# A change to a kernel

A Trainium2 kernel in raw Bass. Each change is traced through the code before it is run; then its result is given, and at the end why.

## The inputs

From the reference program:

~~~python
D_MODEL = 1024
BATCH = 1
SEQ = 256
DEPTH = 2
N_HEADS = 16
HEAD_DIM = D_MODEL // N_HEADS
ROPE_DIM = HEAD_DIM // 4
ROPE_THETA = 500000.0
NSA_KV_HEADS = 4
NSA_GROUP = N_HEADS // NSA_KV_HEADS
CMP_BLOCK = 32
CMP_STRIDE = 16
CMP_HIDDEN = 256
SEL_BLOCK = 64
SEL_TOPK = 16
WINDOW = 512
NSA_Q_CHUNK = 128
NSA_Q_DIM = N_HEADS * HEAD_DIM
NSA_KV_DIM = NSA_KV_HEADS * HEAD_DIM
NSA_IN = NSA_Q_DIM + 6 * NSA_KV_DIM + 3 * N_HEADS
MOBA_BLOCK = 256
MOBA_TOPK = 3
MOBA_Q_CHUNK = 64
D_FF = -(-8 * D_MODEL // (3 * 256)) * 256
ALPHA = (2 * DEPTH) ** 0.25
BETA = (8 * DEPTH) ** -0.25
N_NSA = (DEPTH + 1) // 2
N_MOBA = DEPTH // 2
LN_EPS = 1e-5
LARGE = 1e30
kernel_name = 'hybrid_nsa_moba_deepnorm'
~~~

The reference program's inputs, by name, type and shape:

~~~text
x: float32 [1, 256, 1024]
positions: int32 [1, 256]
nsa_w_in: float32 [1, 1024, 2608]
nsa_w_o: float32 [1, 1024, 1024]
nsa_ck_pos: float32 [1, 32, 64]
nsa_ck_w1: float32 [1, 2048, 256]
nsa_ck_w2: float32 [1, 256, 64]
nsa_cv_pos: float32 [1, 32, 64]
nsa_cv_w1: float32 [1, 2048, 256]
nsa_cv_w2: float32 [1, 256, 64]
moba_w_in: float32 [1, 1024, 3072]
moba_w_o: float32 [1, 1024, 1024]
ffn_wg: float32 [2, 1024, 2816]
ffn_wu: float32 [2, 1024, 2816]
ffn_wd: float32 [2, 2816, 1024]
ln1_g: float32 [2, 1024]
ln1_b: float32 [2, 1024]
ln2_g: float32 [2, 1024]
ln2_b: float32 [2, 1024]
~~~

## The kernel

This version passes the check below. Parts that the changes do not touch are left out, as marked.

~~~python
import math
from contextlib import ExitStack
import numpy as np
import concourse.bass as bass
from concourse import mybir
S = 256
D = 1024
HD = 64
NH = 16
KV = 4
HALF = 2
P = 128
KT = D // P
FF = 2816
FC = 256
NFC = FF // FC
CB = 32
CS = 16
NCMP = (S - CB) // CS + 1
HID = 256
ROPE = HD // 4
THETA = 500000.0
ALPHA = (2 * 2) ** 0.25
EPS = 1e-5
SCALE = HD ** -0.5
NEG = -1e30
UNIT = 2048
SLOTS = 3
NSA_CHUNKS = 5
MOBA_CHUNKS = 6
U_NSA = 0
U_WO0 = U_NSA + 2 * NSA_CHUNKS
U_FF0 = U_WO0 + 4
U_MOBA = U_FF0 + 3 * NFC
U_WO1 = U_MOBA + 2 * MOBA_CHUNKS
U_FF1 = U_WO1 + 4
UNITS = U_FF1 + 3 * NFC
NSA_JOBS = 16
MOBA_JOBS = 8
JOBS = NSA_JOBS + MOBA_JOBS
def build(nc, x_rows, x_cols, stream, w_gates, w1, w2, cpos, positions, norms, out):
# ... lines 42 to 45 left out
    ALU = mybir.AluOpType
    ACT = mybir.ActivationFunctionType
    AX = mybir.AxisListType
    with ExitStack() as ctx:
        def sb(name, shape, dt=f32):
            return ctx.enter_context(nc.sbuf_tensor(name, shape, dt))
        def sem(name):
            return ctx.enter_context(nc.semaphore(name))
        raw = sb("raw", [P, SLOTS, UNIT])
        w_hi = sb("w_hi", [P, SLOTS, UNIT], f32r)
        w_lo = sb("w_lo", [P, SLOTS, UNIT], f32r)
# ... lines 57 to 70 left out
        e_cmp = arena[:, 7168:7680].rearrange("p (h n c) -> p h n c", h=HALF, c=16)
# ... lines 72 to 74 left out
        h_hi = sb("h_hi", [P, HALF, 2, P], f32r)
        h_lo = sb("h_lo", [P, HALF, 2, P], f32r)
        last_hi = sb("last_hi", [P, HALF, 2, P], f32r)
        last_lo = sb("last_lo", [P, HALF, 2, P], f32r)
# ... lines 79 to 81 left out
        w2k_sb = sb("w2k_sb", [P, 2, 2, HD])
        w2v_sb = sb("w2v_sb", [P, 2, HD])
        wg_raw = sb("wg_raw", [P, KT, 48])
        wg_hi = sb("wg_hi", [P, KT, 48], f32r)
        wg_lo = sb("wg_lo", [P, KT, 48], f32r)
        cpos_sb = sb("cpos_sb", [P, 2, CS])
        kcz = sb("kcz", [P, KV, 2, 16])
        vcz = blocks_mem[:, 0:1024].rearrange("p (b n d) -> p b n d", b=2, d=HD)
        cmp_stat = sb("cmp_stat", [P, 4, HALF * NH])
# ... lines 91 to 94 left out
        pos_i = sb("pos_i", [P, HALF], i32)
# ... lines 96 to 113 left out
        ps = ctx.enter_context(nc.psum_tensor("ps", [P, 8, 512], f32))
        raw_in = [sem(f"raw_in{s}") for s in range(SLOTS)]
        hi_ready = sem("hi_ready")
        lo_ready = sem("lo_ready")
        w_used = sem("w_used")
        xT_in = [sem(f"xT_in{q}") for q in range(4)]
        first_in = sem("first_in")
        first_hi = sem("first_hi")
        first_lo = sem("first_lo")
        warm = sem("warm")
        x_in = sem("x_in")
        small_in = sem("small_in")
        w1_in = sem("w1_in")
# ... lines 127 to 129 left out
        a_lo_ready = sem("a_lo_ready")
# ... lines 131 to 148 left out
        s_cmp_ready = sem("s_cmp_ready")
# ... lines 150 to 168 left out
        h_hi_ready = sem("h_hi_ready")
        h_lo_ready = sem("h_lo_ready")
# ... lines 171 to 179 left out
        SMALL = 6
        A_X, A_O0, A_N0, A_N1, A_O1 = 4, 12, 16, 20, 28
        KC, VC, Q0, Q1, KS, KW, MQ0, MQ1, MK0, MK1 = range(10)
        X_QUARTERS = ((0, 0), (1, 0), (0, 1), (1, 1))
        def nsa_job(i):
            t, branch = i // 2, i % 2
            s = branch * KV + t // 2
            return t, s, (128 * s + 64, 128 * s), branch == 0, branch == 1
        def moba_job(i):
            return i, i, (192 * i, 192 * i + 64), True, True
        NSA = dict(jobs=NSA_JOBS, job=nsa_job, j0=0, a0=A_X, u=U_WO0)
        MOBA = dict(jobs=MOBA_JOBS, job=moba_job, j0=NSA_JOBS, a0=A_N1, u=U_WO1)
        MOBA_BANKS = [0, 2, 0, 2, 6, 6]
        SUM_BANK = [0, 4, 0, 4]
        acc_flat = ps[:, :, :].rearrange("p b n -> p (b n)")
        x_cols_raw = twice[:, :, :, :, :].rearrange("p h g t d -> p h (g t d)")
        def x_quarter(of, q):
            half, part = X_QUARTERS[q]
            return of[:, half, 512 * part:512 * (part + 1)]
# ... lines 199 to 201 left out
        hT_ps = ps[:, 2, :].rearrange("p (h t r) -> p h t r", h=HALF, t=2)
        def out_ps(t):
            return ps[:, 6 + t % 2, 0:S].rearrange("p (h r) -> p h r", h=HALF)
        win_ps = ps[:, 2:4, :].rearrange("p b (t r) -> p (b t) r", r=S)
        def set_target(k, lo, hi):
            if k in (Q0, Q1, MQ0, MQ1):
                i = k % 2 if k >= MQ0 else k - Q0
                return qT[lo:hi, 4 * i:4 * i + 4, :]
            i = (k - KS) if k < MQ0 else k - MK0
            return kz[lo:hi, 4 * i:4 * i + 4, lo // HD, :]
        @block.sync
        def _(sp):
            def load_x(q):
                sp.dma_start(x_quarter(x_cols_raw, q), x_quarter(x_cols, q)).then_inc(xT_in[q], 16)
            load_x(0)
            sp.dma_start(raw[:, 0, 0:UNIT // 2], stream[0, :, 0:UNIT // 2]).then_inc(first_in, 16)
            load_x(1)
            sp.dma_start(raw[:, 0, UNIT // 2:UNIT], stream[0, :, UNIT // 2:UNIT]).then_inc(raw_in[0], 16)
            load_x(2)
            load_x(3)
            for s in range(1, SLOTS):
                sp.dma_start(raw[:, s, :], stream[s]).then_inc(raw_in[s], 16)
                if s == 1:
                    sp.dma_start(pos_i[:, :], positions).then_inc(small_in, 16)
                    sp.dma_start(wg_raw[:, :, :], w_gates).then_inc(small_in, 16)
                    sp.dma_start(cpos_sb[:, :, :], cpos).then_inc(small_in, 16)
                    sp.dma_start(w2k_sb[:, :, 0, :], w2[:, 0, :, :]).then_inc(small_in, 16)
                    sp.dma_start(w2k_sb[:, :, 1, :], w2[:, 0, :, :]).then_inc(small_in, 16)
                    sp.dma_start(w2v_sb[:, :, :], w2[:, 1, :, :]).then_inc(small_in, 16)
            with sp.Fori(1, UNITS // SLOTS) as t:
                for s in range(SLOTS):
                    sp.wait_ge(lo_ready, (t - 1) * SLOTS + s + 1)
                    unit = stream[bass.ds(t * SLOTS + s, 1), :, :].rearrange("a p n -> (a p) n")
                    sp.dma_start(raw[:, s, :], unit).then_inc(raw_in[s], 16)
            for part in range(4):
                sp.wait_ge(x_ready, 12 + part + 1)
                half, at = part // 2, slice(512 * (part % 2), 512 * (part % 2 + 1))
                sp.dma_start(out[half, :, at], x[:, half, at]).then_inc(stored, 16)
            sp.wait_ge(stored, 16 * 4)
        @block.gpsimd
        def _(gp):
            steps = [0]
            def link(ins):
                steps[0] += 1
                ins.then_inc(g_step, 1)
                gp.wait_ge(g_step, steps[0])
            nc.gpsimd.memset(minus_half[:, :], -0.5).then_inc(warm, 1)
            freqs = np.power(np.float32(THETA), -np.arange(0, ROPE, 2, dtype=np.float32) / np.float32(ROPE))
            for j in range(ROPE // 2):
                nc.gpsimd.memset(inv[:, j:j + 1], float(freqs[j]))
                nc.gpsimd.memset(inv[:, 8 + j:9 + j], float(freqs[j]))
            nc.gpsimd.memset(phase[:, :, 0:8], 0.0)
            nc.gpsimd.memset(phase[:, 0, 8:16], 0.25)
            nc.gpsimd.memset(phase[:, 1, 8:16], math.pi / 2)
            nc.gpsimd.memset(row_ok[:, :], 1.0)
            nc.gpsimd.memset(own_head[:, :], 1.0)
            nc.gpsimd.memset(causal[:, :, :], 0.0)
            nc.gpsimd.memset(cmp_mask[:, :, :], 0.0)
            nc.gpsimd.memset(hidT[:, :, :, :, :], 0.0)
            nc.gpsimd.memset(kcz[:, :, :, :], 0.0)
            nc.gpsimd.memset(ident_b[:, :], 0.0)
            link(nc.gpsimd.memset(ident[:, :], 0.0))
            for m in (ident, ident_b):
                nc.gpsimd.affine_select(out=m[:, :], in_=m[:, :], compare_op=ALU.not_equal, fill=1.0, base=0,
                                        pattern=[[-1, P]], channel_multiplier=1)
            nc.gpsimd.affine_select(out=causal[:, :, :], in_=causal[:, :, :], compare_op=ALU.is_ge, fill=NEG,
                                    base=0, pattern=[[0, 2], [-1, P]], channel_multiplier=1)
            nc.gpsimd.affine_select(out=cmp_mask[:, :, :], in_=cmp_mask[:, :, :], compare_op=ALU.is_ge, fill=NEG,
                                    base=1 - CB, pattern=[[P, HALF], [-CS, 16]], channel_multiplier=1)
            nc.gpsimd.affine_select(out=row_ok[:, :], in_=row_ok[:, :], compare_op=ALU.is_ge, fill=0.0,
                                    base=1 - CB, pattern=[[P, HALF]], channel_multiplier=1)
            link(nc.gpsimd.affine_select(out=own_head[:, :], in_=own_head[:, :], compare_op=ALU.is_ge, fill=0.0,
                                         base=0, pattern=[[-16, 8]], channel_multiplier=1))
            nc.gpsimd.affine_select(out=own_head[:, :], in_=own_head[:, :], compare_op=ALU.is_ge, fill=0.0,
                                    base=15, pattern=[[16, 8]], channel_multiplier=-1).then_inc(consts, 1)
            nc.gpsimd.memset(kz[:, :, :, :], 0.0).then_inc(consts, 1)
            def load_gain(l):
                gp.dma_start(gain[:, 0, :], norms[l, 0:1, :].to_broadcast([P, D])).then_inc(gain_in, 16)
                gp.dma_start(gain[:, 1, :], norms[l, 1:2, :].to_broadcast([P, D])).then_inc(gain_in, 16)
            def roots(l):
                for half in range(HALF):
                    gp.wait_ge(var_ready, 2 * l + half + 1)
                    link(nc.gpsimd.tensor_scalar(var_eps[:, l, half:half + 1], mean_var[:, l, half, 1:2],
                                                 1.0, EPS, ALU.mult, ALU.add))
                    nc.gpsimd.tensor_tensor(rstd[:, l, half:half + 1], var_eps[:, l, half:half + 1],
                                            minus_half[:, :], ALU.pow).then_inc(rstd_ready, 1)
                if l < 3:
                    gp.wait_ge(x_ready, 4 * (l + 1))
                    load_gain(l + 1)
            load_gain(0)
            gp.wait_ge(hid_done, 1)
            nc.gpsimd.memset(values, 0.0).then_inc(v_zero, 1)
            roots(0)
            gp.wait_ge(pv_done, NSA_JOBS)
            nc.gpsimd.memset(values, 0.0).then_inc(v_zero, 1)
            roots(1)
            roots(2)
            roots(3)
        @block.scalar
        def _(act):
            units = [0]
            def copy(dst, src, scale=1.0):
                return nc.scalar.activation(dst, src, ACT.Copy, scale=scale)
            def round_unit(s, arrived, used):
                act.wait_ge(raw_in[s], arrived)
                if used is not None:
                    act.wait_ge(w_used, used)
                copy(w_hi[:, s, :], raw[:, s, :]).then_inc(hi_ready, 1)
            def round_to(end):
                for u in range(units[0], end):
                    round_unit(u % SLOTS, 16 * (u // SLOTS + 1), u - SLOTS + 1 if u >= SLOTS else None)
                units[0] = max(units[0], end)
            def write_twice(b, lo, hi):
                for t in range(2):
                    last = copy(twice[:, :, lo:hi, t, :],
                                rows[:, b, :, HD * lo:HD * hi].rearrange("p h (g d) -> p h g d", d=HD))
                return last
            def copy_set(k):
                act.wait_ge(turned, k + 1)
                if k == Q0:
                    act.wait_ge(consts, 2)
                copy(set_target(k, 0, HD), (win_ps if k == KW else set_ps)[0:HD]).then_inc(set_a, 1)
            act.wait_ge(warm, 1)
            copy(cmp_stat[:, 3, 0:1], minus_half[:, :])
            def x_hi(q):
                act.wait_ge(xT_in[q], 16)
                copy(x_quarter(a_hi_flat, q), x_quarter(x_cols_raw, q)).then_inc(a_hi_ready, 1)
            x_hi(0)
            act.wait_ge(first_in, 16)
            copy(w_hi[:, 0, 0:UNIT // 2], raw[:, 0, 0:UNIT // 2]).then_inc(first_hi, 1)
            x_hi(1)
            act.wait_ge(raw_in[0], 16)
            copy(w_hi[:, 0, UNIT // 2:UNIT], raw[:, 0, UNIT // 2:UNIT]).then_inc(hi_ready, 1)
            units[0] = 1
            x_hi(2)
            x_hi(3)
            round_to(2)
            act.wait_ge(angles_ready, 1)
            nc.scalar.activation(ang[:, 2], ang[:, 1], ACT.Sin).then_inc(sincos_ready, 1)
            round_to(3)
            def load_w1(piece):
                at = slice(CS // 2 * (piece % 2), CS // 2 * (piece % 2 + 1))
                act.dma_start(w1_sb[:, piece // 2, at], w1[:, piece // 2, at]).then_inc(w1_in, 16)
            load_w1(0)
            act.wait_ge(small_in, 16 * SMALL)
            copy(wg_hi[:, :, :], wg_raw[:, :, :]).then_inc(wg_hi_ready, 1)
            round_to(4)
            load_w1(1)
            act.wait_ge(w_used, 2)
            copy(rows[:, 0, :, :], ps[:, 0:2, :]).then_inc(evac, 1)
            round_to(5)
            load_w1(2)
            act.wait_ge(evac, 1)
            act.wait_ge(a_lo_ready, A_X)
            write_twice(0, 4, 8)
            act.wait_ge(roped, 1)
            write_twice(0, 0, 4).then_inc(twice_ready, 1)
            round_to(6)
            load_w1(3)
            act.wait_ge(w_used, 4)
            copy(rows[:, 1, :, :], ps[:, 2:4, :], SCALE).then_inc(evac, 1)
            round_to(8)
            act.wait_ge(w_used, 6)
            copy(rows[:, 0, :, :], ps[:, 0:2, :], SCALE).then_inc(evac, 1)
            copy_set(Q0)
            round_to(9)
# ... lines 368 to 375 left out
            round_to(10)
            act.wait_ge(w_used, 8)
            copy(rows[:, 1, :, :], ps[:, 2:4, :]).then_inc(evac, 1)
            copy_set(Q1)
            act.wait_ge(roped, 4)
# ... lines 381 to 385 left out
            round_to(11)
            act.wait_ge(s_cmp_ready, 1)
            nc.scalar.activation(e_cmp[:, :, :, :], e_cmp[:, :, :, :], ACT.Exp).then_inc(e_cmp_ready, 1)
            round_to(12)
            act.wait_ge(e_cmpT_done, 1)
            copy(e_cmpT, ps[:, 0, :].rearrange("p (b h r) -> p b h r", b=2, h=HALF)).then_inc(e_cmpT_ready, 1)
            copy_set(KS)
            copy_set(KW)
            act.dma_start(x[:, :, :], x_rows).then_inc(x_in, 16)
            round_to(U_WO0 + 2)
            def attend(jobs, job, j0, a0, u, evacuate_values):
                def exp(i):
                    b = i % 2
                    act.wait_ge(max_ready, j0 + i + 1)
                    if i >= 2:
                        act.wait_ge(pT_done, j0 + i - 1)
                    for half in range(HALF):
                        keys = P * (half + 1)
                        for h in range(2):
                            at = 2 * P * half + h * keys
                            last = nc.scalar.activation(probs[:, b, at:at + keys],
                                                        ps[:, 2 - 2 * half + b, h * keys:(h + 1) * keys], ACT.Exp,
                                                        bias=neg_max[:, j0 + i, half, h:h + 1],
                                                        accum_out=sums[:, j0 + i, half, h:h + 1])
                    last.then_inc(p_ready, 1)
                def outputs_hi(i):
                    act.wait_ge(pv_done, j0 + i + 1)
                    t = job(i)[0]
                    copy(a_hi[:, :, t, :], out_ps(t)).then_inc(a_hi_ready, 1)
                exp(0)
                exp(1)
                round_to(u + 2)
                evacuate_values()
                for i in range(jobs):
                    if i >= 2 and job(i - 2)[4]:
                        outputs_hi(i - 2)
                    if i == jobs - 2:
                        round_to(u + 3)
                    act.wait_ge(pT_done, j0 + i + 1)
                    if i >= 2:
                        act.wait_ge(pv_done, j0 + i - 1)
                    copy(probsT[:, i % 2, 0:512], ps[:, 4, :]).then_inc(pT_ready_a, 1)
                    if i + 2 < jobs:
                        exp(i + 2)
                round_to(u + 4)
                for i in range(jobs - 2, jobs):
                    if job(i)[4]:
                        outputs_hi(i)
            def norm_hi(l, u):
                round_to(u + 2)
                for half in range(HALF):
                    for part in range(2):
                        act.wait_ge(xT_done, 4 * l + 2 * half + part + 1)
                        copy(a_hi[:, half, 4 * part:4 * part + 4, :],
                             ps[:, 4 - SUM_BANK[l] + 2 * half + part, :].rearrange("p (k r) -> p k r", k=4)
                             ).then_inc(a_hi_ready, 1)
                    if half == 0:
                        round_to(u + 3)
            def ffn(u0, c0):
                last_chunk = NFC - 1
                def silu_of(c, whole):
                    act.wait_ge(w_used, whole)
                    nc.scalar.activation(silu[:, :, :], ps[:, 0:2, 0:FC], ACT.Silu).then_inc(silu_ready, 1)
                def hidden_hi(c):
                    act.wait_ge(hT_done, c0 + c + 1)
                    copy(last_hi[:, :, :, :] if c is last_chunk else h_hi[:, :, :, :], hT_ps).then_inc(h_hi_ready, 1)
                def round_in(c, j):
                    round_unit((u0 + j) % SLOTS, ((u0 + j) // SLOTS + 1) * 16 + c * 16, 3 * c + (u0 + j - 2))
                act.wait_ge(first_sums, u0 // U_FF1 + 1)
                nc.scalar.activation(silu[:, 0, :], ps[:, 0, 0:FC], ACT.Silu).then_inc(first_silu, 1)
                act.wait_ge(w_used, u0 + 2)
                nc.scalar.activation(silu[:, 1, :], ps[:, 1, 0:FC], ACT.Silu).then_inc(silu_ready, 1)
                round_to(u0 + 4)
                hidden_hi(0)
                round_to(u0 + 5)
                with act.Fori(1, NFC - 1) as c:
                    round_in(c, 2)
                    silu_of(c, 3 * c + (u0 + 1))
                    round_in(c, 3)
                    hidden_hi(c)
                    round_in(c, 4)
                units[0] = u0 + 3 * (NFC - 1) + 2
                c = last_chunk
                round_to(u0 + 3 * c + 3)
                silu_of(c, u0 + 3 * c + 1)
                hidden_hi(c)
                round_to(min(UNITS, u0 + 3 * c + 5))
            def nsa_values():
                act.wait_ge(w_used, U_WO0)
                act.wait_ge(v_zero, 1)
                copy(values[:, :, 0:1024].rearrange("p h (n t d) -> p h n t d", t=2, d=HD)[:, :, :, 1, :],
                     ps[:, 6:8, :].rearrange("p h (n d) -> p h n d", d=HD)).then_inc(evac, 1)
            def moba_values(n):
                act.wait_ge(w_used, U_MOBA + 2 * (4 + n) + 2)
                tiles = values[:, :, 768 * n:768 * (n + 1)].rearrange("p h (t c) -> p h t c", c=192)
                sums_of = ps[:, 6:8, :].rearrange("p h (t j d) -> p h t j d", j=2, d=HD)
                for j in range(2):
                    last = copy(tiles[:, :, :, 128 * j:128 * j + HD], sums_of[:, :, :, j, :])
                last.then_inc(evac, 1)
# ... lines 485 to 488 left out
            for n in range(MOBA_CHUNKS - 1):
                if 2 <= n:
                    copy_set(MQ0 + n - 2)
                round_to(min(U_MOBA + 2 * n + 4, U_WO1))
                act.wait_ge(w_used, U_MOBA + 2 * n + 2)
                b = n % 2
                if n in (2, 3):
                    act.wait_ge(turned, MQ0 + n - 1)
                if n < 4:
                    copy(rows[:, b, :, :], ps[:, 2 * b:2 * b + 2, :], SCALE if n < 2 else 1.0).then_inc(evac, 1)
                else:
                    act.wait_ge(v_zero, 2)
# ... lines 501 to 508 left out
        def _(dve):
            steps = [0]
            units = [0]
            def link(ins):
                steps[0] += 1
                ins.then_inc(v_step, 1)
                dve.wait_ge(v_step, steps[0])
            def step(ins):
                steps[0] += 1
                ins.then_inc(v_step, 1)
                return steps[0]
            def minus(dst, a, b):
                return nc.vector.tensor_tensor(dst, a, b, ALU.subtract)
            def rest_of_unit(s, rounded):
                dve.wait_ge(hi_ready, rounded)
                minus(w_lo[:, s, :], raw[:, s, :], w_hi[:, s, :].bitcast(f32)).then_inc(lo_ready, 1)
            def rest_to(end):
                for u in range(units[0], end):
                    rest_of_unit(u % SLOTS, u + 1)
                units[0] = max(units[0], end)
            def rotate(b, chunks, count, heads):
                dve.wait_ge(evac, chunks)
                r = rows[:, b, :, 0:heads * HD].rearrange("p h (n d) -> p h n d", d=HD)
                t, u = turn[:, 0, :, 0:heads, :], turn[:, 1, :, 0:heads, :]
                def wide(table, lo, hi):
                    return table[:, :, lo:hi].unsqueeze(2).to_broadcast([P, HALF, heads, hi - lo])
                nc.vector.tensor_tensor(t, r[:, :, :, 0:16], wide(cos2, 0, 16), ALU.mult)
                nc.vector.tensor_tensor(u[:, :, :, 0:8], r[:, :, :, 8:16], wide(sin2, 0, 8), ALU.mult)
                link(nc.vector.tensor_tensor(u[:, :, :, 8:16], r[:, :, :, 0:8], wide(sin2, 8, 16), ALU.mult))
                nc.vector.tensor_tensor(r[:, :, :, 0:16], t, u, ALU.add).then_inc(roped, 1)
                dve.wait_ge(roped, count)
            def copy_set(k):
                dve.wait_ge(turned, k + 1)
                nc.vector.tensor_copy(set_target(k, HD, P), (win_ps if k == KW else set_ps)[HD:P]).then_inc(set_v, 1)
            def x_lo(q):
                dve.wait_ge(a_hi_ready, q + 1)
                minus(x_quarter(a_lo_flat, q), x_quarter(x_cols_raw, q),
                      x_quarter(a_hi_flat, q).bitcast(f32)).then_inc(a_lo_ready, 1)
            def first_rest(part, rounded):
                at = slice(UNIT // 2 * part, UNIT // 2 * (part + 1))
                dve.wait_ge(rounded, 1)
                return minus(w_lo[:, 0, at], raw[:, 0, at], w_hi[:, 0, at].bitcast(f32))
            x_lo(0)
            first_rest(0, first_hi).then_inc(first_lo, 1)
            x_lo(1)
            first_rest(1, hi_ready).then_inc(lo_ready, 1)
            units[0] = 1
            x_lo(2)
            x_lo(3)
            rest_to(2)
            dve.wait_ge(small_in, 16 * SMALL)
            dve.wait_ge(consts, 1)
            link(nc.vector.tensor_copy(pos_f[:, :], pos_i[:, :]))
            link(nc.vector.tensor_tensor(ang[:, 0], pos_f[:, :].unsqueeze(2).to_broadcast([P, HALF, 16]),
                                         inv[:, :].unsqueeze(1).to_broadcast([P, HALF, 16]), ALU.mult))
            link(nc.vector.scalar_tensor_tensor(ang[:, 1], ang[:, 0], 1.0 / (2 * math.pi),
                                                phase[:, 0:1, :].to_broadcast([P, HALF, 16]), ALU.mult, ALU.add))
            ROUND = 1.5 * 2.0 ** 23
# ... lines 567 to 574 left out
            LIMIT = 3.1415925
            nc.vector.tensor_scalar(ang[:, 1], ang[:, 0], LIMIT, -LIMIT, ALU.min, ALU.max).then_inc(angles_ready, 1)
            rest_to(3)
            dve.wait_ge(wg_hi_ready, 1)
            minus(wg_lo[:, :, :], wg_raw[:, :, :], wg_hi[:, :, :].bitcast(f32)).then_inc(wg_lo_ready, 1)
            dve.wait_ge(sincos_ready, 1)
            nc.vector.tensor_copy(cos2[:, :, 0:8], ang[:, 2, :, 8:16])
# ... lines 582 to 619 left out
            last.then_inc(kv_cmp_ready, 1)
            dve.wait_ge(s_cmp_done, 1)
            link(nc.vector.tensor_tensor(
                e_cmp[:, :, :, :], ps[:, 1, :].rearrange("p (h n c) -> p h n c", h=HALF, c=16),
                cmp_mask[:, :, :].unsqueeze(2).to_broadcast([P, HALF, NH, 16]), ALU.add))
            link(nc.vector.tensor_reduce(cmp_stat[:, 0, :].rearrange("p (h n) -> p h n", h=HALF), e_cmp, AX.X, ALU.max))
            minus(e_cmp, e_cmp, cmp_stat[:, 0, :].rearrange("p (h n) -> p h n", h=HALF).unsqueeze(3).to_broadcast([P, HALF, NH, 16])).then_inc(s_cmp_ready, 1)
            rest_to(11)
            dve.wait_ge(e_cmp_ready, 1)
            link(nc.vector.tensor_reduce(cmp_stat[:, 1, :].rearrange("p (h n) -> p h n", h=HALF), e_cmp, AX.X, ALU.add))
            link(nc.vector.reciprocal(cmp_stat[:, 2, :], cmp_stat[:, 1, :]))
            dve.wait_ge(gates_ready, 1)
            by_head = cmp_stat[:, 2:4, :].rearrange("p s (h n) -> p s h n", h=HALF)
# ... lines 633 to 640 left out
            def attend(jobs, job, j0, a0, u):
                def row_maxima(i):
                    b = i % 2
                    dve.wait_ge(s_ready, j0 + i + 1)
                    for half in range(HALF):
                        keys = P * (half + 1)
                        last = nc.vector.tensor_reduce(
                            neg_max[:, j0 + i, half, :],
                            ps[:, 2 - 2 * half + b, 0:2 * keys].rearrange("p (h k) -> p h k", h=2), AX.X, ALU.max, negate=True)
                    last.then_inc(max_ready, 1)
                def scale_probs(i):
                    dve.wait_ge(p_ready, j0 + i + 1)
                    link(nc.vector.reciprocal(coef[:, j0 + i, :, :], sums[:, j0 + i, :, :]))
                    if j0 == 0:
                        t, branch = i // 2, i % 2
                        link(nc.vector.tensor_tensor(coef[:, i, :, :], coef[:, i, :, :],
                                                     gates[:, :, 2 * t:2 * t + 2, 1 + branch], ALU.mult))
                    for half in range(HALF):
                        keys = P * (half + 1)
                        for h in range(2):
                            at = slice(2 * P * half + h * keys, 2 * P * half + (h + 1) * keys)
                            last = nc.vector.tensor_scalar(probs[:, i % 2, at], probs[:, i % 2, at],
                                                           coef[:, j0 + i, half, h:h + 1], None, ALU.mult)
                    last.then_inc(p_scaled, 1)
                def outputs_lo(i):
                    t = job(i)[0]
                    dve.wait_ge(a_hi_ready, a0 + t + 1)
                    minus(a_lo[:, :, t, :], out_ps(t), a_hi[:, :, t, :].bitcast(f32)).then_inc(a_lo_ready, 1)
                row_maxima(0)
                row_maxima(1)
                scale_probs(0)
                rest_to(u + 2)
                for i in range(jobs):
                    if i >= 2 and job(i - 2)[4]:
                        outputs_lo(i - 2)
                    if i + 2 < jobs:
                        row_maxima(i + 2)
                    dve.wait_ge(pT_done, j0 + i + 1)
                    if i >= 2:
                        dve.wait_ge(pv_done, j0 + i - 1)
                    nc.vector.tensor_copy(probsT[:, i % 2, 512:768], ps[:, 5, 0:256]).then_inc(pT_ready_v, 1)
                    if i + 1 < jobs:
                        scale_probs(i + 1)
                    if i == jobs - 2:
                        rest_to(u + 3)
                rest_to(u + 4)
                for i in range(jobs - 2, jobs):
                    if job(i)[4]:
                        outputs_lo(i)
            def norm(l, u, a0):
                def quarter_sums(half, part):
                    if half == 1 and (part == 1 or l % 2 == 0):
                        dve.wait_ge(w_used, u - 1 + part)
                    else:
                        dve.wait_ge(sums_done, 5 * (l // 2) + 2 * (l % 2) + 2 * half + part + 1)
                def add_residual(half, part):
                    at = slice(512 * part, 512 * (part + 1))
                    quarter_sums(half, part)
                    return step(nc.vector.scalar_tensor_tensor(x[:, half, at], x[:, half, at], ALPHA,
                                                               ps[:, SUM_BANK[l] + 2 * half + part, :], ALU.mult, ALU.add))
                def quarter_statistics(half, part):
                    dve.wait_ge(v_step, add_residual(half, part))
                    return step(nc.vector.bn_stats(bn[:, part, :], x[:, half, 512 * part:512 * (part + 1)]))
                def last_quarter_statistics(half):
                    dve.wait_ge(v_step, quarter_statistics(half, 1))
                    nc.vector.bn_aggr(mean_var[:, l, half, :], bn[:, :, :].rearrange("p a b -> p (a b)")).then_inc(var_ready, 1)
                    dve.wait_ge(var_ready, 2 * l + half + 1)
                def finish(half):
                    for part in range(2):
                        at = slice(512 * part, 512 * (part + 1))
                        last = step(nc.vector.scalar_tensor_tensor(x[:, half, at], x[:, half, at], mean_var[:, l, half, 0:1],
                                                                   gain[:, 0, at], ALU.subtract, ALU.mult))
                    dve.wait_ge(rstd_ready, 2 * l + half + 1)
                    dve.wait_ge(v_step, last)
                    for part in range(2):
                        at = slice(512 * part, 512 * (part + 1))
                        nc.vector.scalar_tensor_tensor(x[:, half, at], x[:, half, at], rstd[:, l, half:half + 1],
                                                       gain[:, 1, at], ALU.mult, ALU.add).then_inc(x_ready, 1)
                def columns_lo(half, part):
                    dve.wait_ge(a_hi_ready, a0 + 2 * half + part + 1)
                    minus(a_lo[:, half, 4 * part:4 * part + 4, :],
                          ps[:, 4 - SUM_BANK[l] + 2 * half + part, :].rearrange("p (k r) -> p k r", k=4),
                          a_hi[:, half, 4 * part:4 * part + 4, :].bitcast(f32)).then_inc(a_lo_ready, 1)
                dve.wait_ge(gain_in, 32 * (l + 1))
                if l == 0:
                    dve.wait_ge(x_in, 16)
                quarter_statistics(0, 0)
                last_quarter_statistics(0)
                finish(0)
                if l < 3:
                    rest_to(u + 1)
                quarter_statistics(1, 0)
                if l < 3:
                    columns_lo(0, 0)
                    columns_lo(0, 1)
                    rest_to(u + 2)
                last_quarter_statistics(1)
                finish(1)
                if l < 3:
                    columns_lo(1, 0)
                    columns_lo(1, 1)
            def ffn(u0, c0):
                last_chunk = NFC - 1
                def hidden(c):
                    dve.wait_ge(silu_ready, c0 + c + 1)
                    nc.vector.tensor_tensor(h_rows[:, :, :], silu[:, :, :], ps[:, 0:2, FC:2 * FC],
                                            ALU.mult).then_inc(h_ready, 1)
                def hidden_lo(c):
                    dve.wait_ge(h_hi_ready, c0 + c + 1)
                    hi, lo = (last_hi[:, :, :, :], last_lo[:, :, :, :]) if c is last_chunk else (h_hi[:, :, :, :], h_lo[:, :, :, :])
                    minus(lo, hT_ps, hi.bitcast(f32)).then_inc(h_lo_ready, 1)
                def rest_in(c, j):
                    rest_of_unit((u0 + j) % SLOTS, 3 * c + (u0 + j + 1))
                dve.wait_ge(first_silu, u0 // U_FF1 + 1)
                nc.vector.tensor_tensor(h_rows[:, 0, :], silu[:, 0, :], ps[:, 0, FC:2 * FC], ALU.mult).then_inc(first_h, 1)
                dve.wait_ge(silu_ready, c0 + 1)
                nc.vector.tensor_tensor(h_rows[:, 1, :], silu[:, 1, :], ps[:, 1, FC:2 * FC], ALU.mult).then_inc(h_ready, 1)
                rest_to(u0 + 4)
                hidden_lo(0)
                rest_to(u0 + 5)
                with dve.Fori(1, NFC - 1) as c:
                    rest_in(c, 2)
                    hidden(c)
                    rest_in(c, 3)
                    hidden_lo(c)
                    rest_in(c, 4)
                units[0] = u0 + 3 * (NFC - 1) + 2
                c = last_chunk
                rest_to(u0 + 3 * c + 3)
                hidden(c)
                hidden_lo(c)
                rest_to(min(UNITS, u0 + 3 * c + 4))
            attend(**NSA)
            norm(0, U_FF0, A_O0)
            rest_to(U_FF0 + 3)
            ffn(U_FF0, 0)
            rest_to(U_MOBA + 1)
# ... lines 778 to 794 left out
        def _(pe):
            def product(dst, hi, lo, m_hi, m_lo, start, stop):
                nc.tensor.matmul(dst, hi, m_hi, start=start, stop=False)
                nc.tensor.matmul(dst, hi, m_lo, start=False, stop=False)
                return nc.tensor.matmul(dst, lo, m_hi, start=False, stop=stop)
            def rows_by_weights(u, unit, half, bank, tiles=range(4)):
                s = u % SLOTS
                for k in tiles:
                    at = slice(512 * k, 512 * (k + 1))
                    kt = 4 * unit + k
                    last = product(ps[:, bank, :], a_hi[:, half, kt, :], a_lo[:, half, kt, :],
                                   w_hi[:, s, at], w_lo[:, s, at], start=kt == 0, stop=kt == KT - 1)
                return last
            def chunk(u, banks, count=None, last_use=True):
                for unit in range(2):
                    pe.wait_ge(lo_ready, (u if count is None else count) + unit + 1)
                    for half in range(HALF):
                        last = rows_by_weights(u + unit, unit, half, banks[half])
                    last.then_inc(w_used, 1)
            def values_product(u, unit, halves):
                pe.wait_ge(lo_ready, u + unit + 1)
                for half in halves:
                    last = rows_by_weights(u + unit, unit, half, 6 + half)
                if 1 in halves:
                    last.then_inc(w_used, 1)
            def turn_x(l, half):
                for part in range(2):
                    pe.wait_ge(x_ready, 4 * l + 2 * half + part + 1)
                    for k in range(4 * part, 4 * part + 4):
                        at = 512 * (4 - SUM_BANK[l]) + 1024 * half + P * k
                        last = nc.tensor.transpose(acc_flat[:, at:at + P], x[:, half, P * k:P * (k + 1)], ident[:, :])
                    last.then_inc(xT_done, 1)
            def first_chunk(u, ready, l):
                for half in range(HALF):
                    if half == 1:
                        turn_x(l, half)
                    for unit in range(2):
                        pe.wait_ge(a_lo_ready, ready + 2 * half + unit + 1)
                        pe.wait_ge(lo_ready, u + unit + 1)
                        last = rows_by_weights(u + unit, unit, half, half)
                        if half == 1:
                            last.then_inc(w_used, 1)
                    if half == 0 and l % 2 == 0:
                        last.then_inc(first_sums, 1)
            def set_free(k):
                if k > Q0:
                    pe.wait_ge(set_a, k - 2)
                pe.wait_ge(set_v, k)
            def turn_rows(k, b):
                for t in range(4):
                    for half in range(HALF):
                        last = nc.tensor.transpose(set_ps[:, t, P * half:P * (half + 1)],
                                                   rows[:, b, half, P * t:P * (t + 1)], ident[:, :])
                last.then_inc(turned, 1)
            def turn_twice(g0, dst):
                for g in range(KV):
                    for half in range(HALF):
                        last = nc.tensor.transpose(dst[:, g, P * half:P * (half + 1)],
                                                   twice[:, half, g0 + g, :, :].rearrange("p t d -> p (t d)"), ident[:, :])
                last.then_inc(turned, 1)
            for part, split in ((0, first_lo), (1, lo_ready)):
                pe.wait_ge(split, 1)
                for half in range(HALF):
                    pe.wait_ge(a_lo_ready, half + 1)
                    last = rows_by_weights(0, 0, half, half, tiles=range(2 * part, 2 * part + 2))
            last.then_inc(w_used, 1)
            pe.wait_ge(lo_ready, 2)
            for half in range(HALF):
                pe.wait_ge(a_lo_ready, 2 + half + 1)
                last = rows_by_weights(1, 1, half, half)
            last.then_inc(w_used, 1)
            chunk(2, (2, 3))
            pe.wait_ge(consts, 1)
            pe.wait_ge(twice_ready, 1)
            turn_twice(0, set_ps)
            turn_twice(4, ps[:, 6:8, :].rearrange("p b (t r) -> p (b t) r", r=S))
            pe.wait_ge(evac, 1)
# ... lines 872 to 956 left out
            def weigh_values(job, j0, i, a0):
# ... lines 958 to 961 left out
                if t >= 2 and first:
                    pe.wait_ge(a_lo_ready, a0 + t - 1)
                dst = ps[:, 6 + t % 2, 0:S]
                if j0 == 0 and first:
# ... lines 966 to 974 left out
            def attend(jobs, job, j0, a0, u):
                for i in range(jobs):
                    if i + 2 < jobs:
                        scores(job, j0, i + 2)
                    else:
                        if i == jobs - 2:
                            pe.wait_ge(lo_ready, u + 1)
                            pe.wait_ge(a_lo_ready, a0 + 4)
                            pe.wait_ge(p_ready, j0 + jobs - 1)
                        half = i - (jobs - 2)
                        last = rows_by_weights(u, 0, half, 2 * half)
                        if half == 1:
                            last.then_inc(w_used, 1)
                    turn_probs(j0 + i)
                    if i == 1:
                        pe.wait_ge(evac, NSA_CHUNKS + (MOBA_CHUNKS if j0 > 0 else 0))
                        if j0 == 0:
                            pe.wait_ge(e_cmpT_ready, 1)
                    if i >= 1:
                        weigh_values(job, j0, i - 1, a0)
                weigh_values(job, j0, jobs - 1, a0)
            def output_weights(u, a0, l):
                for half in range(HALF):
                    for unit, tiles, c in ((1, 0, 1), (2, 1, 0), (3, 1, 1)):
                        pe.wait_ge(lo_ready, u + unit + 1)
                        if unit == 2:
                            pe.wait_ge(a_lo_ready, a0 + 8)
# ... lines 1002 to 1009 left out
                def down_part(s, half, k, hi, lo, start, stop, c):
                    at = slice(1024 * k + 512 * c, 1024 * k + 512 * (c + 1))
                    return product(ps[:, 4 + 2 * half + c, :], hi[:, half, k, :], lo[:, half, k, :],
                                   w_hi[:, s, at], w_lo[:, s, at], start=start, stop=stop)
                def down(s, start):
                    for half in range(HALF):
                        for k in range(2):
                            for c in range(2):
                                last = down_part(s, half, k, h_hi, h_lo, start and k == 0, False, c)
                    last.then_inc(w_used, 1)
                def turn_hidden(c):
                    pe.wait_ge(h_ready, c0 + c + 1)
                    for half in range(HALF):
                        for t in range(2):
                            last = nc.tensor.transpose(hT_ps[:, half, t, :], h_rows[:, half, P * t:P * (t + 1)], ident[:, :])
                    last.then_inc(hT_done, 1)
                def step(c):
                    chunk(u0 + 2, (0, 1), count=3 * c + (u0 - 1))
                    pe.wait_ge(h_lo_ready, c0 + c)
                    pe.wait_ge(lo_ready, 3 * c + (u0 + 2))
                    down((u0 + 1) % SLOTS, False)
                    turn_hidden(c)
# ... lines 1032 to 1103 left out
def _unit(block):
    return block.reshape(-1, P, block.shape[-1]).transpose(1, 0, 2).reshape(P, -1)
def _columns(w, lo, hi):
    return [_unit(w[512 * i:512 * (i + 1), lo:hi]) for i in range(2)]
def _output(w):
    cols = [_columns(w, 512 * c, 512 * (c + 1)) for c in range(2)]
    return [cols[c][tiles] for tiles in range(2) for c in range(2)]
def _network(wg, wu, wd):
    units = []
    for c in range(NFC):
        at = slice(FC * c, FC * (c + 1))
        units += _columns(np.concatenate([wg[:, at], wu[:, at]], axis=1), 0, 2 * FC)
        if c > 0:
            units.append(_unit(wd[FC * (c - 1):FC * c]))
    units.append(_unit(wd[FC * (NFC - 1):]))
    return units
def kernel(x, positions, nsa_w_in, nsa_w_o, nsa_ck_pos, nsa_ck_w1, nsa_ck_w2, nsa_cv_pos, nsa_cv_w1, nsa_cv_w2,
# ... lines 1121 to 1126 left out
    part = [w_in[:, kv + 256 * i:kv + 256 * (i + 1)] for i in range(6)]
    chunks = [np.concatenate([part[0], part[1]], axis=1), w_in[:, 0:512], w_in[:, 512:1024],
              np.concatenate([part[2], part[4]], axis=1), np.concatenate([part[3], part[5]], axis=1)]
    units = [u for c in chunks for u in _columns(c, 0, 512)]
# ... lines 1131 to 1136 left out
    def halves(w):
        return w.reshape(2, CS, HD, -1).transpose(0, 2, 1, 3).reshape(P, CS, -1)
# ... lines 1139 to 1153 left out
    for name, value in arrays.items():
        arrays[name] = np.ascontiguousarray(value)
        ins[name] = nc.dram_tensor(name, arrays[name].shape, mybir.dt.from_np(arrays[name].dtype),
                                   kind="ExternalInput").ap()
    out = nc.dram_tensor("out", [HALF, P, D], mybir.dt.float32, kind="ExternalOutput").ap()
# ... lines 1159 to 1163 left out
~~~

## The check

Each version is built for the chip and then run in the instruction-level simulator with its race detector on. The run must end, and the outputs must be finite and agree with the reference within bounds. A version can fail by a data race, a semaphore race, a deadlock, NaN or inf, wrong values, a read of memory that it has not written, or a refusal by the build. The simulator fills memory that was never written with NaN and refuses most reads of bytes that still belong to an earlier tile.

## Change 1, to the kernel above

~~~diff
--- before.py
+++ after.py
@@ -213,21 +213,24 @@
         def _(sp):
             def load_x(q):
                 sp.dma_start(x_quarter(x_cols_raw, q), x_quarter(x_cols, q)).then_inc(xT_in[q], 16)
+            def load_half(u, part):
+                at = slice(UNIT // 2 * part, UNIT // 2 * (part + 1))
+                sp.dma_start(raw[:, u, at], stream[u, :, at]).then_inc(first_in if part == 0 else raw_in[u], 16)
             load_x(0)
-            sp.dma_start(raw[:, 0, 0:UNIT // 2], stream[0, :, 0:UNIT // 2]).then_inc(first_in, 16)
+            load_half(0, 0)
             load_x(1)
-            sp.dma_start(raw[:, 0, UNIT // 2:UNIT], stream[0, :, UNIT // 2:UNIT]).then_inc(raw_in[0], 16)
+            load_half(0, 1)
             load_x(2)
+            load_half(1, 0)
             load_x(3)
-            for s in range(1, SLOTS):
-                sp.dma_start(raw[:, s, :], stream[s]).then_inc(raw_in[s], 16)
-                if s == 1:
-                    sp.dma_start(pos_i[:, :], positions).then_inc(small_in, 16)
-                    sp.dma_start(wg_raw[:, :, :], w_gates).then_inc(small_in, 16)
-                    sp.dma_start(cpos_sb[:, :, :], cpos).then_inc(small_in, 16)
-                    sp.dma_start(w2k_sb[:, :, 0, :], w2[:, 0, :, :]).then_inc(small_in, 16)
-                    sp.dma_start(w2k_sb[:, :, 1, :], w2[:, 0, :, :]).then_inc(small_in, 16)
-                    sp.dma_start(w2v_sb[:, :, :], w2[:, 1, :, :]).then_inc(small_in, 16)
+            load_half(1, 1)
+            sp.dma_start(pos_i[:, :], positions).then_inc(small_in, 16)
+            sp.dma_start(wg_raw[:, :, :], w_gates).then_inc(small_in, 16)
+            sp.dma_start(cpos_sb[:, :, :], cpos).then_inc(small_in, 16)
+            sp.dma_start(w2k_sb[:, :, 0, :], w2[:, 0, :, :]).then_inc(small_in, 16)
+            sp.dma_start(w2k_sb[:, :, 1, :], w2[:, 0, :, :]).then_inc(small_in, 16)
+            sp.dma_start(w2v_sb[:, :, :], w2[:, 1, :, :]).then_inc(small_in, 16)
+            sp.dma_start(raw[:, 2, :], stream[2]).then_inc(raw_in[2], 16)
             with sp.Fori(1, UNITS // SLOTS) as t:
                 for s in range(SLOTS):
                     sp.wait_ge(lo_ready, (t - 1) * SLOTS + s + 1)
@@ -326,19 +329,25 @@
             def x_hi(q):
                 act.wait_ge(xT_in[q], 16)
                 copy(x_quarter(a_hi_flat, q), x_quarter(x_cols_raw, q)).then_inc(a_hi_ready, 1)
+            def half_hi(u, part):
+                at = slice(UNIT // 2 * part, UNIT // 2 * (part + 1))
+                if part == 0:
+                    act.wait_ge(first_in, 16 * (u + 1))
+                else:
+                    act.wait_ge(raw_in[u], 16)
+                copy(w_hi[:, u, at], raw[:, u, at]).then_inc(first_hi if part == 0 else hi_ready, 1)
             x_hi(0)
-            act.wait_ge(first_in, 16)
-            copy(w_hi[:, 0, 0:UNIT // 2], raw[:, 0, 0:UNIT // 2]).then_inc(first_hi, 1)
+            half_hi(0, 0)
             x_hi(1)
-            act.wait_ge(raw_in[0], 16)
-            copy(w_hi[:, 0, UNIT // 2:UNIT], raw[:, 0, UNIT // 2:UNIT]).then_inc(hi_ready, 1)
-            units[0] = 1
+            half_hi(0, 1)
             x_hi(2)
+            half_hi(1, 0)
             x_hi(3)
-            round_to(2)
+            half_hi(1, 1)
+            units[0] = 2
+            round_to(3)
             act.wait_ge(angles_ready, 1)
             nc.scalar.activation(ang[:, 2], ang[:, 1], ACT.Sin).then_inc(sincos_ready, 1)
-            round_to(3)
             def load_w1(piece):
                 at = slice(CS // 2 * (piece % 2), CS // 2 * (piece % 2 + 1))
                 act.dma_start(w1_sb[:, piece // 2, at], w1[:, piece // 2, at]).then_inc(w1_in, 16)
@@ -442,13 +451,12 @@
                     if half == 0:
                         round_to(u + 3)
             def ffn(u0, c0):
-                last_chunk = NFC - 1
                 def silu_of(c, whole):
                     act.wait_ge(w_used, whole)
                     nc.scalar.activation(silu[:, :, :], ps[:, 0:2, 0:FC], ACT.Silu).then_inc(silu_ready, 1)
-                def hidden_hi(c):
+                def hidden_hi(c, hi=h_hi):
                     act.wait_ge(hT_done, c0 + c + 1)
-                    copy(last_hi[:, :, :, :] if c is last_chunk else h_hi[:, :, :, :], hT_ps).then_inc(h_hi_ready, 1)
+                    copy(hi[:, :, :, :], hT_ps).then_inc(h_hi_ready, 1)
                 def round_in(c, j):
                     round_unit((u0 + j) % SLOTS, ((u0 + j) // SLOTS + 1) * 16 + c * 16, 3 * c + (u0 + j - 2))
                 act.wait_ge(first_sums, u0 // U_FF1 + 1)
@@ -465,10 +473,10 @@
                     hidden_hi(c)
                     round_in(c, 4)
                 units[0] = u0 + 3 * (NFC - 1) + 2
-                c = last_chunk
+                c = NFC - 1
                 round_to(u0 + 3 * c + 3)
                 silu_of(c, u0 + 3 * c + 1)
-                hidden_hi(c)
+                hidden_hi(c, last_hi)
                 round_to(min(UNITS, u0 + 3 * c + 5))
             def nsa_values():
                 act.wait_ge(w_used, U_WO0)
@@ -544,18 +552,20 @@
                 dve.wait_ge(a_hi_ready, q + 1)
                 minus(x_quarter(a_lo_flat, q), x_quarter(x_cols_raw, q),
                       x_quarter(a_hi_flat, q).bitcast(f32)).then_inc(a_lo_ready, 1)
-            def first_rest(part, rounded):
+            def half_lo(u, part):
                 at = slice(UNIT // 2 * part, UNIT // 2 * (part + 1))
-                dve.wait_ge(rounded, 1)
-                return minus(w_lo[:, 0, at], raw[:, 0, at], w_hi[:, 0, at].bitcast(f32))
+                dve.wait_ge(first_hi if part == 0 else hi_ready, u + 1)
+                minus(w_lo[:, u, at], raw[:, u, at],
+                      w_hi[:, u, at].bitcast(f32)).then_inc(first_lo if part == 0 else lo_ready, 1)
             x_lo(0)
-            first_rest(0, first_hi).then_inc(first_lo, 1)
+            half_lo(0, 0)
             x_lo(1)
-            first_rest(1, hi_ready).then_inc(lo_ready, 1)
-            units[0] = 1
+            half_lo(0, 1)
             x_lo(2)
+            half_lo(1, 0)
             x_lo(3)
-            rest_to(2)
+            half_lo(1, 1)
+            units[0] = 2
             dve.wait_ge(small_in, 16 * SMALL)
             dve.wait_ge(consts, 1)
             link(nc.vector.tensor_copy(pos_f[:, :], pos_i[:, :]))
@@ -623,7 +633,8 @@
                 e_cmp[:, :, :, :], ps[:, 1, :].rearrange("p (h n c) -> p h n c", h=HALF, c=16),
                 cmp_mask[:, :, :].unsqueeze(2).to_broadcast([P, HALF, NH, 16]), ALU.add))
             link(nc.vector.tensor_reduce(cmp_stat[:, 0, :].rearrange("p (h n) -> p h n", h=HALF), e_cmp, AX.X, ALU.max))
-            minus(e_cmp, e_cmp, cmp_stat[:, 0, :].rearrange("p (h n) -> p h n", h=HALF).unsqueeze(3).to_broadcast([P, HALF, NH, 16])).then_inc(s_cmp_ready, 1)
+            minus(e_cmp, e_cmp, cmp_stat[:, 0, :].rearrange("p (h n) -> p h n", h=HALF).unsqueeze(3)
+                  .to_broadcast([P, HALF, NH, 16])).then_inc(s_cmp_ready, 1)
             rest_to(11)
             dve.wait_ge(e_cmp_ready, 1)
             link(nc.vector.tensor_reduce(cmp_stat[:, 1, :].rearrange("p (h n) -> p h n", h=HALF), e_cmp, AX.X, ALU.add))
@@ -740,15 +751,13 @@
                     columns_lo(1, 0)
                     columns_lo(1, 1)
             def ffn(u0, c0):
-                last_chunk = NFC - 1
                 def hidden(c):
                     dve.wait_ge(silu_ready, c0 + c + 1)
                     nc.vector.tensor_tensor(h_rows[:, :, :], silu[:, :, :], ps[:, 0:2, FC:2 * FC],
                                             ALU.mult).then_inc(h_ready, 1)
-                def hidden_lo(c):
+                def hidden_lo(c, hi=h_hi, lo=h_lo):
                     dve.wait_ge(h_hi_ready, c0 + c + 1)
-                    hi, lo = (last_hi[:, :, :, :], last_lo[:, :, :, :]) if c is last_chunk else (h_hi[:, :, :, :], h_lo[:, :, :, :])
-                    minus(lo, hT_ps, hi.bitcast(f32)).then_inc(h_lo_ready, 1)
+                    minus(lo[:, :, :, :], hT_ps, hi[:, :, :, :].bitcast(f32)).then_inc(h_lo_ready, 1)
                 def rest_in(c, j):
                     rest_of_unit((u0 + j) % SLOTS, 3 * c + (u0 + j + 1))
                 dve.wait_ge(first_silu, u0 // U_FF1 + 1)
@@ -765,10 +774,10 @@
                     hidden_lo(c)
                     rest_in(c, 4)
                 units[0] = u0 + 3 * (NFC - 1) + 2
-                c = last_chunk
+                c = NFC - 1
                 rest_to(u0 + 3 * c + 3)
                 hidden(c)
-                hidden_lo(c)
+                hidden_lo(c, last_hi, last_lo)
                 rest_to(min(UNITS, u0 + 3 * c + 4))
             attend(**NSA)
             norm(0, U_FF0, A_O0)
@@ -805,7 +814,7 @@
                     last = product(ps[:, bank, :], a_hi[:, half, kt, :], a_lo[:, half, kt, :],
                                    w_hi[:, s, at], w_lo[:, s, at], start=kt == 0, stop=kt == KT - 1)
                 return last
-            def chunk(u, banks, count=None, last_use=True):
+            def chunk(u, banks, count=None):
                 for unit in range(2):
                     pe.wait_ge(lo_ready, (u if count is None else count) + unit + 1)
                     for half in range(HALF):
@@ -852,17 +861,13 @@
                         last = nc.tensor.transpose(dst[:, g, P * half:P * (half + 1)],
                                                    twice[:, half, g0 + g, :, :].rearrange("p t d -> p (t d)"), ident[:, :])
                 last.then_inc(turned, 1)
-            for part, split in ((0, first_lo), (1, lo_ready)):
-                pe.wait_ge(split, 1)
-                for half in range(HALF):
-                    pe.wait_ge(a_lo_ready, half + 1)
-                    last = rows_by_weights(0, 0, half, half, tiles=range(2 * part, 2 * part + 2))
-            last.then_inc(w_used, 1)
-            pe.wait_ge(lo_ready, 2)
-            for half in range(HALF):
-                pe.wait_ge(a_lo_ready, 2 + half + 1)
-                last = rows_by_weights(1, 1, half, half)
-            last.then_inc(w_used, 1)
+            for u in range(2):
+                for part, split in ((0, first_lo), (1, lo_ready)):
+                    pe.wait_ge(split, u + 1)
+                    for half in range(HALF):
+                        pe.wait_ge(a_lo_ready, 2 * u + half + 1)
+                        last = rows_by_weights(u, u, half, half, tiles=range(2 * part, 2 * part + 2))
+                last.then_inc(w_used, 1)
             chunk(2, (2, 3))
             pe.wait_ge(consts, 1)
             pe.wait_ge(twice_ready, 1)
~~~

### Trace

1. Hunks in order.
- sync: new `load_half(u, part)`. `raw[:, 0]` and `raw[:, 1]` arrive in halves; part 0 of both increments `first_in`, part 1 increments `raw_in[u]`. The six small loads and `raw[:, 2]` follow.
- scalar: new `half_hi(u, part)` writes halves of `w_hi[:, u]`, waits on `first_in` or `raw_in[u]`, increments `first_hi` or `hi_ready`; `round_to(3)` moves ahead of the `angles_ready` wait.
- scalar ffn: `hidden_hi` takes `hi` as an argument, default `h_hi`; the last call passes `last_hi`.
- vector: `half_lo(u, part)` writes `w_lo` halves, increments `first_lo` or `lo_ready`; `units[0] = 2`.
- vector: a line break in the `e_cmp` subtraction.
- vector ffn: `hidden_lo` takes `hi`, `lo`.
- tensor: `chunk` loses the argument `last_use`; the opening loop runs unit 1 in halves too, with waits `u + 1`.

2. Sync data. `at` is 0:1024 or 1024:2048. `raw[:, u, at]` with `stream[u, :, at]` is [128, 1024] on both sides for u = 0 and 1. The four halves cover slots 0 and 1, and `stream[2]` covers slot 2. No bytes are missing or written twice. In the loop at t = 1, `lo_ready >= 1` precedes the reload of slot 0, `>= 2` that of slot 1. `lo_ready` reaches 2 after `half_lo(1, 1)`, later on the vector queue than `half_lo(1, 0)`. Does that cover the read of the first half too? The vector queue is strict FIFO in execution and both are reads of `raw`, with `half_lo(1,1)` starting after a wait for `hi_ready`; slot 0 had the same pattern with `first_rest(0)` before `first_rest(1)`. The Trainium skill describes the following operation as starting once the pipe is drained, so this read is complete.

3. Semaphore `first_in`. What increments it now? `load_half(0, 0)` by 16 and `load_half(1, 0)` by 16. Sync issues, with no wait in between: x quarter 0, `load_half(0, 0)`, x quarter 1, `load_half(0, 1)`, x quarter 2, `load_half(1, 0)`. Is anything on sync waiting before the sixth? The first `sp.wait_ge` is inside `sp.Fori`, so nothing does. Both DMAs can be in flight together.

4. The wait side: `act.wait_ge(first_in, 16 * (u + 1))`. For u = 0 the value is 16. Each 128-partition DMA posts its 16 as +1 from each of 16 DMA engines as that engine finishes. The Trainium skill (DMA: Bandwidth & Descriptors) states that when two DMAs in flight share one semaphore, the wait for the first one's count can pass before it has landed, because the later one's early completions fill the count. Say 15 engines have finished `load_half(0, 0)` and one fast engine has also finished `load_half(1, 0)`: 15 + 1 = 16, and `copy(w_hi[:, 0, 0:1024], raw[:, 0, 0:1024])` starts with eight partitions not landed.

5. Does another wait order the pair? Before this copy the scalar engine waits only on `warm` and `xT_in[0]`. `xT_in[0]` belongs to the quarter issued before both, and says nothing about `load_half(0, 0)`. Does being on one queue help? The skill says completion is not FIFO per issuing engine and that the engines finish independently. Within one engine its strongly ordered increments do keep order, but the sum over engines does not. So the wait for 16 can be met by different increments. The old code had a single DMA on `first_in`, which made 16 its full count.

6. The second wait, 32, is the total of both DMAs, so it is exact. `raw_in[0]` and `raw_in[1]` each receive one DMA before the loop; loop reloads sit behind `lo_ready`, which depends on the first wait. `xT_in[q]` has one DMA each. `small_in` is waited for at 96, all six. Only the value 16 of `first_in` is open.

7. Scalar compute increments. `first_hi` goes 1, 2 and `hi_ready` 1, 2 on one in-order queue. Slots 0 and 1 are fresh, so no `w_used` wait is needed. `units[0] = 2`, then `round_to(3)` handles u = 2: waits `raw_in[2] >= 16`, `used` None, `hi_ready` to 3. Could moving it before `angles_ready` deadlock? The slot 2 load waits for nothing; the vector engine reaches `angles_ready` after `small_in`, `consts` and its own steps, none depending on `hi_ready` 3. No cycle shows in the printed lines (567 to 574 are left out).

8. Vector. `half_lo(0, 0)` waits `first_hi >= 1`; `half_lo(0, 1)` waits `hi_ready >= 1`; `half_lo(1, 0)` waits `first_hi >= 2`; `half_lo(1, 1)` waits `hi_ready >= 2`. These are the exact positions of the matching writes: `hi_ready` 2 comes only from `half_hi(1, 1)`. The alternation with `x_lo` matches the scalar order of `x_hi`, so neither side blocks.

9. Tensor opening loop. u = 0: `first_lo >= 1`, tiles 0 and 1, then `lo_ready >= 1`, tiles 2 and 3, `w_used` 1. u = 1: `first_lo >= 2`, then `a_lo_ready` 3 and 4 for halves 0 and 1. `X_QUARTERS` puts (0, 1) third and (1, 1) fourth, which fits. kt runs 4 to 7 with `start=kt == 0` false and `stop` at 7; banks 0 and 1 accumulate as before. `w_used` reaches 2. At u = 0 part 1, `lo_ready >= 1` also covers a later value harmlessly.

10. ffn arguments. In the loops `hidden_hi(c)` and `hidden_lo(c)` use `h_hi` and `h_lo`. The last chunk writes `last_hi`, `last_lo`, all shaped [128, 2, 2, 128] and f32r, as the former `is` test chose. The tensor side of ffn is partly left out and is not touched. `last_use` has no printed caller, and the line break changes no value.

11. Weighing. Buffers, counts and arithmetic hold elsewhere. The one fault is the wait for 16 on `first_in` with two unordered DMAs adding to it. The ambiguity is present on every run, met at the second scalar copy, whatever the data timing; stale or NaN data would be only a possible consequence. The forecast is that the race detector reports the semaphore.

Verdict before the run: it fails with a semaphore race (chance of passing: 8 in 100).

### Result

The version failed with a semaphore race.

~~~text
SemaphoreRace: Activation (I-219) waits for semaphore $110 first_in >= 16, which can be met by SP (I-53) (incremented it to 16) and also by SP (I-57) (incremented it to 32): on hardware the wait may pass after either.
~~~

## Trying a fix

Steps 4 and 5 found it: I-53 is `load_half(0, 0)`, which brings `first_in` to 16, and I-57 is `load_half(1, 0)`, which brings it to 32. I-219 is the wait for 16 in `half_hi(0, 0)`. Each first half needs its own semaphore.

~~~diff
--- before.py
+++ after.py
@@ -118,5 +118,5 @@
         w_used = sem("w_used")
         xT_in = [sem(f"xT_in{q}") for q in range(4)]
-        first_in = sem("first_in")
+        first_in = [sem(f"first_in{u}") for u in range(2)]
         first_hi = sem("first_hi")
         first_lo = sem("first_lo")
@@ -216,5 +216,5 @@
             def load_half(u, part):
                 at = slice(UNIT // 2 * part, UNIT // 2 * (part + 1))
-                sp.dma_start(raw[:, u, at], stream[u, :, at]).then_inc(first_in if part == 0 else raw_in[u], 16)
+                sp.dma_start(raw[:, u, at], stream[u, :, at]).then_inc((first_in if part == 0 else raw_in)[u], 16)
             load_x(0)
             load_half(0, 0)
@@ -333,5 +333,5 @@
                 at = slice(UNIT // 2 * part, UNIT // 2 * (part + 1))
                 if part == 0:
-                    act.wait_ge(first_in, 16 * (u + 1))
+                    act.wait_ge(first_in[u], 16)
                 else:
                     act.wait_ge(raw_in[u], 16)
~~~

Each `first_in[u]` now receives one DMA, so 16 is its full count. Both first halves can still be in flight together, and `raw_in[0]` and `raw_in[1]` gain later increments only behind `lo_ready`. One more semaphore is allocated, which should fit, though the left-out declarations are not counted. A left-out use of `first_in` or a second hidden fault is unlikely: the counts of `first_hi`, `first_lo`, `hi_ready` and `lo_ready` each come from one engine in order. Chance of passing: 93 in 100.

The patched version passed the check.

The run confirms that one semaphore for each first half removes the reported race, and that no other fault shows in the checker; the patched version was not run on a chip. The patch cures the fault. It gives up one more semaphore and nothing of the change: both units still arrive in halves, and both first halves may still be in flight together. Another cure gives up that overlap: `load_half(1, 0)` issued after sync had itself waited for `first_in >= 16` would also be safe on one semaphore.

## Why change 1 failed

The rule comes from the Trainium skill, DMA: Bandwidth & Descriptors: one semaphore per in-flight slot, because two DMAs in flight on one semaphore can satisfy a wait early. Before the change a single DMA incremented `first_in`, so 16 was its full count. That page reports stale partitions on trn2 in such a case, so on a chip the copy could read stale bytes too. This kernel on a chip: not run.

The trace in hindsight. The forecast was right, by the true cause; steps 3 to 5 decided it.

Step 2 is false in "starting once the pipe is drained": the Trainium skill adds that a next operation that is not held starts earlier. Step 11 is false in "met at the second scalar copy": `copy(cmp_stat[:, 3, 0:1], minus_half[:, :])` and `x_hi(0)` come first, so it is the third.

The passing run of the patched version finds no fault in the `first_hi`, `hi_ready`, `first_lo` and `lo_ready` counts or in the moved `round_to(3)`, as the checker sees them. Step 7 rested partly on left-out lines.

To carry over. When a load is split and a second DMA is added to an existing semaphore, check whether a wait for less than the total can pass while both DMAs are in flight. A cumulative 16, 32 count is safe when the later DMA is ordered after that wait, or after the full completion of the DMA that the wait counts. Otherwise each DMA needs its own semaphore, or every wait must take the total, as the waits for 96 on `small_in` do.
